# A change to a kernel

A Trainium2 kernel in Tile. Each change is traced through the code before it is run; then its result is given, and at the end why.

## The inputs

From the reference program:

~~~python
D_MODEL = 1024
BATCH = 1
SEQ = 512
DEPTH = 1
HEAD_DIM = 128
DSA_HEADS = 4
MOBA_HEADS = 4
IDX_HEADS = 8
IDX_DIM = 64
DSA_TOPK_MAX = 256
MOBA_BLOCK = 256
MOBA_TOPK = 3
D_FF = -(-8 * D_MODEL // 768) * 256
ROPE_THETA = 10000.0
EPS = 1e-6
NEG = -1e30
DSA_Q_BLOCK = 128
MOBA_Q_BLOCK = 32
DSA_W = DSA_HEADS * HEAD_DIM
MOBA_W = MOBA_HEADS * HEAD_DIM
IN_SIZES = (DSA_W, DSA_W, DSA_W, IDX_HEADS * IDX_DIM, IDX_DIM, IDX_HEADS,
            MOBA_W, MOBA_W, MOBA_W, D_MODEL, D_MODEL)
IN_W = sum(IN_SIZES)
N_MOD = 6
kernel_name = "hybrid_dsa_moba_gated_block"
_drawn_inputs = setup_inputs
def setup_inputs(seed: int = 0) -> dict:
    key = jax.random.key(seed)
    ks = jax.random.split(key, 16)
    f32 = jnp.float32
    def w(k, shape, fan_in):
        return jax.random.normal(k, shape, f32) * fan_in ** -0.5
    def gain(k, shape):
        return 1.0 + 0.02 * jax.random.normal(k, shape, f32)
    return {
        "x": jax.random.normal(ks[0], (BATCH, SEQ, D_MODEL), f32),
        "c": jax.random.normal(ks[1], (BATCH, D_MODEL), f32),
        "w_mod": w(ks[2], (DEPTH, D_MODEL, N_MOD * D_MODEL), D_MODEL),
        "b_mod": 0.02 * jax.random.normal(ks[3], (DEPTH, N_MOD * D_MODEL), f32),
        "g_mix_norm": gain(ks[4], (DEPTH, D_MODEL)),
        "g_ffn_norm": gain(ks[5], (DEPTH, D_MODEL)),
        "w_in": w(ks[6], (DEPTH, D_MODEL, IN_W), D_MODEL),
        "g_q_dsa": gain(ks[7], (DEPTH, HEAD_DIM)),
        "g_k_dsa": gain(ks[8], (DEPTH, HEAD_DIM)),
        "g_q_moba": gain(ks[9], (DEPTH, HEAD_DIM)),
        "g_k_moba": gain(ks[10], (DEPTH, HEAD_DIM)),
        "w_br_dsa": w(ks[11], (DEPTH, DSA_W, D_MODEL), DSA_W),
        "w_br_moba": w(ks[12], (DEPTH, MOBA_W, D_MODEL), MOBA_W),
        "w_out": w(ks[13], (DEPTH, D_MODEL, D_MODEL), D_MODEL),
        "w_gate_up": w(ks[14], (DEPTH, D_MODEL, 2 * D_FF), D_MODEL),
        "w_down": w(ks[15], (DEPTH, D_FF, D_MODEL), D_FF),
    }
def setup_inputs(seed=0):
    import zlib
    import numpy as np
    out = dict(_drawn_inputs(seed))
    spreads = {}
    factors = {'g_mix_norm': 7.535,
     'g_ffn_norm': 4.032,
     'g_q_dsa': 8.0,
     'g_k_dsa': 8.0,
     'g_q_moba': 8.0,
     'g_k_moba': 8.0}
    for name, (base, spread) in spreads.items():
        noise = np.random.default_rng([zlib.crc32(name.encode()), seed]).standard_normal(out[name].shape)
        drawn = base * np.exp(spread * noise) if base else spread * noise
        out[name] = __import__('jax').numpy.asarray(drawn.astype(out[name].dtype))
    for name, factor in factors.items():
        out[name] = (out[name] * factor).astype(out[name].dtype)
    return out
~~~

## The kernel

This version passes the check below. Parts that the changes do not touch are left out, as marked.

~~~python
from contextlib import ExitStack
import numpy as np
import concourse.bass as bass
import concourse.tile as tile
from concourse import mybir
from concourse.masks import make_identity
from concourse._compat import with_exitstack
F32 = mybir.dt.float32
F32R = mybir.dt.float32r
AF = mybir.ActivationFunctionType
ALU = mybir.AluOpType
AX = mybir.AxisListType
P = 128
S = 512
D = 1024
NT = S // P
NK = D // P
HD = 128
NH = 4
IH = 8
ID = 64
TOPK = 128
DFF = 2816
NF = DFF // P
EPS = 1e-6
NEG = -1e30
LOW = -3e38
SCALE = float(np.float32(HD) ** np.float32(-0.5))
IDX_SCALE = (IH ** -0.5) * (ID ** -0.5)
# ... lines 30 to 35 stand in the diff
def layer(ctx, tc, x, vecs, w_mod, w_in, g_q_dsa, g_k_dsa, g_q_moba, g_k_moba,
          w_br_dsa, w_br_moba, w_out, w_gate_up, w_down, cosh, sinh, cosi, sini, out):
    nc = tc.nc
    PS = bass.MemoryType.PSUM
    cp = ctx.enter_context(tc.tile_pool(name="cp", bufs=1))
    reg = ctx.enter_context(tc.tile_pool(name="reg", bufs=1))
    wp = ctx.enter_context(tc.tile_pool(name="wp", bufs=3))
    sm = ctx.enter_context(tc.tile_pool(name="sm", bufs=2))
    pp = ctx.enter_context(tc.tile_pool(name="pp", bufs=1, space=PS))
    NB = {"H": 4, "O": 4, "K": 4, "V": 2, "g": 16, "gu": 2, "s": 3, "pT": 2, "cg": 2}
    uid = [0]
    last_dma = [None]
    def t(tag, shape, dt=F32):
        uid[0] += 1
        return reg.tile(shape, dt, name=f"{tag}_{uid[0]}", tag=tag, bufs=NB[tag])
    def small(shape, dt=F32, bufs=4, tag=None):
        uid[0] += 1
        tag = tag or "m" + "_".join(str(v) for v in shape)
        return sm.tile(shape, dt, name=f"{tag}_{uid[0]}", tag=tag, bufs=bufs)
    NPB = {"acc": 4, "s": 2, "tr": 1, "pv": 1}
    def ps(tag, shape=(P, 512), dt=F32):
        uid[0] += 1
        return pp.tile(list(shape), dt, name=f"ps{tag}_{uid[0]}", tag="ps" + tag, bufs=NPB[tag])
    def split(hi, lo, src):
        nc.scalar.copy(hi, src)
        nc.vector.tensor_tensor(out=lo, in0=src, in1=hi.bitcast(F32), op=ALU.subtract)
    def mm3(acc, lh, ll, rh, rl, first, last):
        nc.tensor.matmul(acc, lh, rh, start=first, stop=False)
        nc.tensor.matmul(acc, lh, rl, start=False, stop=False)
        nc.tensor.matmul(acc, ll, rh, start=False, stop=last)
    def wchunk(parts, nk, width, hl=None, pri=True, eng=None):
        uid[0] += 1
        def body():
            st = wp.tile([P, nk, width], F32, name=f"st_{uid[0]}", tag="st")
            o = 0
            for src in parts:
                n = src.shape[1]
                last_dma[0] = nc.sync.dma_start(st[:, :, o:o + n], src.rearrange("(k p) n -> p k n", p=P))
                o += n
            if hl is None:
                h = wp.tile([P, nk, width], F32R, name=f"wh_{uid[0]}", tag="wh")
                l = wp.tile([P, nk, width], F32R, name=f"wl_{uid[0]}", tag="wl")
            else:
                h, l = hl
            nc.scalar.copy(h, st)
            (eng or nc.vector).tensor_tensor(out=l, in0=st, in1=h.bitcast(F32), op=ALU.subtract)
            return h, l
        if pri:
            with tc.high_priority():
                return body()
        return body()
    rows = t("pT", [72, P])
    nc.sync.dma_start(rows, vecs)
    wmv = w_mod.rearrange("(k p) n -> p k n", p=P)
    xv = x.rearrange("o (t p) d -> p (o t) d", p=P)
    def load_strip(k):
        strip = t("K", [P, 2, NK, P])
        for m in (1, 0):
            nc.sync.dma_start(strip[:, m], wmv[:, :, m * D + k * P:m * D + (k + 1) * P])
        return strip
    strips = [load_strip(0), load_strip(1)]
    xa = [t("O", [P, 2, D]) for _ in range(2)]
    for i in range(NT):
        nc.sync.dma_start(xa[i // 2][:, i % 2, :], xv[:, i, :])
    eye = t("pT", [P, P])
    one = cp.tile([P, 1], F32, name="one")
    mhalf = cp.tile([P, 4], F32, name="mhalf")
    cmask = cp.tile([P, S], F32, name="cmask")
    identr = cp.tile([P, P], F32R, name="identr")
    ident = identr.bitcast(F32)
    cols = cp.tile([P, 72], F32, name="cols")
    cs = cp.tile([P, NK], F32, name="cs")
    gmix, gffn, bm = cols[:, 8:16], cols[:, 16:24], cols[:, 24:72]
    bm1 = cp.tile([P, NK], F32, name="bm1")
    mcol = cp.tile([P, 48], F32, name="mcol")
    acol = cp.tile([P, 2, NK], F32, name="acol")
    ssx = cp.tile([P, NT], F32, name="ssx")
    Hh = [t("H", [P, 4, S], F32R) for _ in range(2)]
    Hl = [t("H", [P, 4, S], F32R) for _ in range(2)]
    def hk(k, a=0, b=S):
        return Hh[k // 4][:, k % 4, a:b], Hl[k // 4][:, k % 4, a:b]
    def rstd_of(ss, n, width):
        r = small([P, width])
        nc.gpsimd.tensor_scalar(r, ss, 1.0 / n, EPS, op0=ALU.mult, op1=ALU.add)
        nc.gpsimd.tensor_tensor(out=r, in0=r, in1=mhalf[:, :width], op=ALU.pow)
        return r
# ... lines 122 to 125 left out
    def first_group(k, wh, wl, between):
        hh, hl = hk(k)
        sls = [slice(i * P, (i + 1) * P) for i in range(NT)]
        for accs, ws, n, tiles in ((acc_k, slice(0, 512), 512, range(NT)),
                                   (acc_ia, slice(512, 832), N_IA, range(1, NT))):
            for i in tiles:
                nc.tensor.matmul(accs[i][:, :n], hh[:, sls[i]], wh[:, 0, ws], start=k == 0, stop=False)
                nc.tensor.matmul(accs[i][:, :n], hh[:, sls[i]], wl[:, 0, ws], start=False, stop=False)
            between()
            between = lambda: None
            for i in tiles:
                nc.tensor.matmul(accs[i][:, :n], hl[:, sls[i]], wh[:, 0, ws], start=False, stop=k == NK - 1)
    engines = {mybir.EngineType.PE, mybir.EngineType.Activation, mybir.EngineType.DVE, mybir.EngineType.Pool}
    with tc.manual_schedule(engines=engines):
        make_identity(nc, eye)
        nc.vector.memset(one, 1.0)
        nc.vector.memset(mhalf, -0.5)
        nc.vector.tensor_copy(identr, eye)
        pr = ps("tr", (P, 72))
        nc.tensor.transpose(pr, rows, ident[:72, :72])
        nc.vector.tensor_copy(cols, pr)
        nc.scalar.activation(cs, cols[:, 0:8], AF.Silu)
        nc.vector.tensor_scalar(bm1, bm[:, 8:16], 1.0, None, op0=ALU.add)
        nc.gpsimd.memset(cmask, 0.0)
        nc.gpsimd.affine_select(out=cmask, in_=cmask, pattern=[[-1, S]], compare_op=ALU.is_ge, fill=NEG,
                                base=S - P, channel_multiplier=1)
        pc = ps("tr", (P, 2))
        for m in (1, 0):
            for j in range(NK):
                nc.tensor.matmul(pc[:, m:m + 1], strips[0][:, m, j, :], cs[:, j:j + 1], start=j == 0,
                                 stop=j == NK - 1)
        junk = t("V", [P, D])
        xnT = [t("O", [P, 4, S]) for _ in range(2)]
        tags = ["tr", "pv", "s", "s"] + ["acc"] * 4
        sums = [None] * NK
        def add_up(k, j0, j1):
            if j0 == 0:
                sums[k] = t("gu", [P, 2, P])
            for j in range(j0, j1):
                for m in (1, 0):
                    dst = sums[k][:, m, :]
                    if j == 0:
                        nc.vector.tensor_scalar(dst, strips[k][:, m, 0, :], cs[:, 0:1], None, op0=ALU.mult)
                    else:
                        nc.vector.scalar_tensor_tensor(dst, strips[k][:, m, j, :], cs[:, j:j + 1], dst,
                                                       op0=ALU.mult, op1=ALU.add)
        shift_scale(0, pc)
        xps = [ps(g) for g in tags]
        for i in range(NT):
            xi = xa[i // 2][:, i % 2, :]
            nc.scalar.activation(junk, xi, AF.Square, accum_out=ssx[:, i:i + 1])
            r = rstd_of(ssx[:, i:i + 1], D, 1)
            nc.vector.tensor_scalar(xi, xi, r, None, op0=ALU.mult)
            for k in range(NK):
                nc.tensor.transpose(xps[k][:, i * P:(i + 1) * P], xi[:, k * P:(k + 1) * P], ident)
            add_up(1, 2 * i, 2 * i + 2)
        def modulate(k, src, eng):
            hf = t("s", [P, S])
            nc.scalar.activation(hf, src, AF.Identity, bias=mcol[:, k:k + 1], scale=acol[:, 0, k:k + 1])
            hh, hl = hk(k)
            nc.scalar.copy(hh, hf)
            eng.tensor_tensor(out=hl, in0=hf, in1=hh.bitcast(F32), op=ALU.subtract)
        def load_first(k):
            return wchunk([w_in[k * P:(k + 1) * P, C_KA:C_KA + 512], w_in[k * P:(k + 1) * P, C_QI:C_QI + N_IA]],
                          1, 832, pri=False, eng=nc.gpsimd)
        ws = [load_first(0)]
        strips.append(load_strip(2))
        for k in (4, 5):
            nc.vector.tensor_copy(xnT[1][:, k - 4, :], xps[k])
        modulate(0, xps[0], nc.vector)
        for k in (6, 7, 1, 2, 3):
            nc.scalar.copy(xnT[k // 4][:, k % 4, :], xps[k])
        acc_k = [ps("acc") for _ in range(NT)]
        acc_ia = [None] + [ps("pv"), ps("s"), ps("s")]
        for k in range(1, NK):
            ws.append(load_first(k))
            if k + 2 < NK:
                strips.append(load_strip(k + 2))
            pc = ps("tr", (P, 2))
            if k > 1:
                add_up(k, 2, NK)
            def sum_up():
                for m in (1, 0):
                    nc.tensor.matmul(pc[:, m:m + 1], sums[k][:, m, :], one, start=True, stop=True)
            first_group(k - 1, *ws[k - 1], sum_up)
            if k + 1 < NK:
                add_up(k + 1, 0, 2)
# ... lines 213 to 261 stand in the diff
    nc.gpsimd.dma_start(csi[:, 0], cosi.rearrange("(t p) d -> p t d", p=P))
# ... lines 263 to 343 stand in the diff
        cg = t("cg", [P, NT, HD])
        sg = t("cg", [P, NT, HD])
        hd = HD // 2
        gv = gb.rearrange("p (o d) -> p o d", o=1)
        nc.gpsimd.tensor_tensor(out=cg, in0=cosd, in1=gv.to_broadcast([P, NT, HD]), op=ALU.mult)
        nc.gpsimd.tensor_tensor(out=sg[:, :, 0:hd], in0=sind[:, :, 0:hd],
                                in1=gv[:, :, hd:].to_broadcast([P, NT, hd]), op=ALU.mult)
# ... lines 351 to 423 stand in the diff
            pg = ps("tr")
            for j in range(4):
                nc.tensor.matmul(pg[:, j * P:(j + 1) * P],
                                 mcol[:, j0 + half * 4 + j:j0 + half * 4 + j + 1].to_broadcast([P, P]), ident,
                                 start=True, stop=True)
            g = t("gu", [P, 512])
# ... lines 430 to 456 stand in the diff
                wh, wl = wchunk([wb[k2 * 256:(k2 + 1) * 256, half * 512:half * 512 + 512]], 2, 512)
                for kk in range(2):
                    k = 2 * k2 + kk
                    for f in range(4):
                        fs = slice(f * P, (f + 1) * P)
# ... lines 462 to 472 stand in the diff
    x1 = [t("V", [P, 2, D]) for _ in range(2)]
    for i in range(NT):
        nc.gpsimd.dma_start(x1[i // 2][:, i % 2, :], xv[:, i, :])
    def mk(k, i):
        sl = slice(i * P, (i + 1) * P)
        return Mh[k // 4][:, k % 4, sl], Ml[k // 4][:, k % 4, sl]
    def residual(acc, gt, i, half):
        hs = slice(half * 512, half * 512 + 512)
        tmp = t("s", [P, 512])
        nc.vector.tensor_tensor(out=tmp, in0=acc, in1=gt[half], op=ALU.mult)
        xs = x1[i // 2][:, i % 2, hs]
        nc.vector.tensor_tensor(out=xs, in0=xs, in1=tmp, op=ALU.add)
        return xs
    accs = [ps("acc") for _ in range(NT)]
    for k2 in range(NK // 2):
        wh, wl = wchunk([w_out[k2 * 256:(k2 + 1) * 256, 0:512]], 2, 512)
        for kk in range(2):
            k = 2 * k2 + kk
            for i in range(NT):
                mh, ml = mk(k, i)
                mm3(accs[i], mh, ml, wh[:, kk], wl[:, kk], k == 0, k == NK - 1)
    for i in range(NT):
        residual(accs[i], gtm, i, 0)
    wo = []
    for k in range(NK):
        hl = t("g", [P, 1, 512], F32R), t("g", [P, 1, 512], F32R)
        wo.append(wchunk([w_out[k * P:(k + 1) * P, 512:1024]], 1, 512, hl, pri=False))
    Gh = [t("H", [P, 4, S], F32R) for _ in range(2)]
    Gl = [t("H", [P, 4, S], F32R) for _ in range(2)]
    ss2 = cp.tile([P, NT, 2], F32, name="ss2")
    for i in range(NT):
        acc = ps("acc")
        for k in range(NK):
            mh, ml = mk(k, i)
            h, l = wo[k]
            mm3(acc, mh, ml, h[:, 0], l[:, 0], k == 0, k == NK - 1)
        residual(acc, gtm, i, 1)
        xr = x1[i // 2][:, i % 2, :]
        for half in range(2):
            junk = t("pT", [P, 512])
            nc.scalar.activation(junk, xr[:, half * 512:half * 512 + 512], AF.Square,
                                 accum_out=ss2[:, i, half:half + 1])
        sst = small([P, 1], tag="sst")
        nc.vector.tensor_tensor(out=sst, in0=ss2[:, i, 0:1], in1=ss2[:, i, 1:2], op=ALU.add)
        r = rstd_of(sst, D, 1)
        for half in range(2):
            xn = t("s", [P, 512])
            nc.vector.tensor_scalar(xn, xr[:, half * 512:half * 512 + 512], r, None, op0=ALU.mult)
            pt = ps("tr", (P, 4, P))
            for j in range(4):
                nc.tensor.transpose(pt[:, j, :], xn[:, j * P:(j + 1) * P], ident)
            hf = t("pT", [P, 4, P])
            for j in range(4):
                k = half * 4 + j
                nc.scalar.activation(hf[:, j, :], pt[:, j, :], AF.Identity, bias=mcol[:, 24 + k:25 + k],
# ... lines 528 to 534 stand in the diff
        accs = [ps(a) for a in tg]
        cg, cu = gi * 256, DFF + gi * 256
        def src(k0, n):
            rs = slice(k0 * P, (k0 + n) * P)
            return [w_gate_up[rs, cg:cg + 256], w_gate_up[rs, cu:cu + 256]]
        if gi == 0:
            w0 = []
            for k2 in range(NK // 2):
                w = t("O", [P, 2, 2, 512], F32R)
                w0.append(wchunk(src(2 * k2, 2), 2, 512, (w[:, 0], w[:, 1]), pri=False))
            for part in range(2):
                sl = slice(part * 256, part * 256 + 256)
                for k in range(NK):
                    for f in range(4):
                        fs = slice(f * P, (f + 1) * P)
                        mm3(accs[f][:, sl], w0[k // 2][0][:, k % 2, fs], w0[k // 2][1][:, k % 2, fs],
                            Gh[k // 4][:, k % 4, sl], Gl[k // 4][:, k % 4, sl], k == 0, k == NK - 1)
        else:
            for k2 in range(NK // 2):
                wh, wl = wchunk(src(2 * k2, 2), 2, 512)
                for kk in range(2):
                    k = 2 * k2 + kk
                    for f in range(4):
                        fs = slice(f * P, (f + 1) * P)
                        mm3(accs[f], wh[:, kk, fs], wl[:, kk, fs], Gh[k // 4][:, k % 4, :], Gl[k // 4][:, k % 4, :],
                            k == 0, k == NK - 1)
        if gi < 4:
            dst = [(t("g", [P, S], F32R), t("g", [P, S], F32R)) for _ in range(2)]
        else:
            b = t("K" if gi < 8 else "O", [P, 4, S], F32R)
            dst = [(b[:, 0, :], b[:, 1, :]), (b[:, 2, :], b[:, 3, :])]
        for f in range(2):
            sg = t("s", [P, S])
            nc.scalar.activation(sg, accs[f], AF.Silu)
# ... lines 569 to 574 stand in the diff
        hs = slice(half * 512, half * 512 + 512)
        for k2 in range(NF // 2):
            wh, wl = wchunk([w_down[k2 * 256:(k2 + 1) * 256, hs]], 2, 512)
            order = [(kk, i) for kk in range(2) for i in range(NT)]
            if k2 == NF // 2 - 1:
                order = [(kk, i) for i in range(NT) for kk in range(2)]
            for kk, i in order:
                k = 2 * k2 + kk
                sl = slice(i * P, (i + 1) * P)
                mm3(accs[i], act[k][0][:, sl], act[k][1][:, sl], wh[:, kk], wl[:, kk], k == 0, k == NF - 1)
        for i in range(NT):
            xs = residual(accs[i], gtf, i, half)
            nc.sync.dma_start(out.rearrange("o (t p) d -> p (o t) d", p=P)[:, i, hs], xs)
_INS = ["x", "vecs", "w_mod", "w_in", "g_q_dsa", "g_k_dsa", "g_q_moba",
        "g_k_moba", "w_br_dsa", "w_br_moba", "w_out", "w_gate_up", "w_down"]
_OUTS = [((1, S, D), "float32")]
def _rope(dim):
    inv = (10000.0 ** (-np.arange(0, dim, 2) / dim)).astype(np.float32)
    ang = np.arange(S, dtype=np.float32)[:, None] * inv[None, :]
    cos, sin = np.cos(ang), np.sin(ang)
    return (np.ascontiguousarray(np.concatenate([cos, cos], 1), dtype=np.float32),
            np.ascontiguousarray(np.concatenate([-sin, sin], 1), dtype=np.float32))
def kernel(**inputs):
    import concourse.bacc as _bacc
    from concourse.bass_utils import run_bass_kernel_spmd as _run
    nc = _bacc.Bacc("TRN2", target_bir_lowering=False, num_devices=1)
    arrays, args = {}, []
    feeds = []
    inputs["vecs"] = np.concatenate([np.asarray(inputs[n]).reshape(-1, P)
                                     for n in ("c", "g_mix_norm", "g_ffn_norm", "b_mod")])
    for name in _INS:
        a = np.ascontiguousarray(inputs[name])
        if name.startswith("w_"):
            a = a.reshape(a.shape[1:])
        feeds.append((name, a))
    for name, a in zip(("cosh", "sinh", "cosi", "sini"), _rope(HD) + _rope(ID)):
        feeds.append((name, a))
    for name, a in feeds:
        arrays[f"in_{name}_dram"] = a
        args.append(nc.dram_tensor(f"in_{name}_dram", a.shape, mybir.dt.from_np(a.dtype), kind="ExternalInput").ap())
    for i, (shape, dtype) in enumerate(_OUTS):
        dt = mybir.dt.from_np(np.dtype(dtype))
        args.append(nc.dram_tensor(f"out_{i}_dram", shape, dt, kind="ExternalOutput").ap())
# ... lines 618 to 622 left out
~~~

## The check

Each version is built for the chip and then run in the instruction-level simulator with its race detector on. The run must end, and the outputs must be finite and agree with the reference within bounds. A version can fail by a data race, a semaphore race, a deadlock, NaN or inf, wrong values, a read of memory that it has not written, or a refusal by the build. The simulator fills memory that was never written with NaN and refuses most reads of bytes that still belong to an earlier tile. Tile gives a tile its slot at its first write; tiles of one tag take their slots in the order in which the code first writes them, while other ready work may be reordered; a deadlock over slots is found when the kernel is built.

## Change 1, to the kernel above

~~~diff
--- before.py
+++ after.py
@@ -30,6 +30,7 @@
 C_QA, C_KA, C_VA, C_QI = 0, 512, 1024, 1536
 C_QB, C_KB, C_VB, C_GA, C_GB = 2120, 2632, 3144, 3656, 4680
 C_KI = 1856
+TOPK_STEP = (0, 3, 2, 2)
 N_IA = 320
 N_IB = 264
 @with_exitstack
@@ -213,49 +214,64 @@
             shift_scale(k, pc)
             modulate(k, xnT[k // 4][:, k % 4, :], nc.gpsimd)
         first_group(NK - 1, *ws[NK - 1], lambda: None)
-    def proj(col, n, accs, tiles=range(NT), mods=None):
-        for k2 in range(NK // 2):
-            wh, wl = wchunk([w_in[k2 * 256:(k2 + 1) * 256, col:col + n]], 2, n)
-            if mods is not None:
-                mod_step(mods + k2, last_dma[0])
-            for kk in range(2):
-                k = 2 * k2 + kk
-                hh, hl = hk(k)
-                for i in tiles:
-                    sl = slice(i * P, (i + 1) * P)
-                    mm3(accs[i][:, :n], hh[:, sl], hl[:, sl], wh[:, kk], wl[:, kk], k == 0, k == NK - 1)
-    mod_acc = {}
-    def mod_step(step, after):
-        half, k = divmod(step, NK)
-        base = 2 * D + half * 2048
-        if k == 0:
-            mod_acc[half] = t("O", [P, 2048])
-        acc = mod_acc[half]
-        ld = t("O", [P, 2048])
-        with tc.issue_after(after.ins):
-            nc.sync.dma_start(ld, w_mod[k * P:(k + 1) * P, base:base + 2048])
-        with tc.high_priority():
-            if k == 0:
-                nc.vector.tensor_scalar(acc, ld, cs[:, 0:1], None, op0=ALU.mult)
-            else:
-                nc.vector.scalar_tensor_tensor(acc, ld, cs[:, k:k + 1], acc, op0=ALU.mult, op1=ALU.add)
-        if k == NK - 1:
-            pc = ps("tr", (P, 16))
-            for j in range(16):
-                nc.tensor.matmul(pc[:, j:j + 1], acc[:, j * P:(j + 1) * P], one, start=True, stop=True)
-            j0 = 16 + half * 16
-            nc.vector.tensor_tensor(out=mcol[:, j0:j0 + 16], in0=pc, in1=bm[:, j0:j0 + 16], op=ALU.add)
-            if half:
-                nc.vector.tensor_scalar(acol[:, 1, :], mcol[:, 32:40], 1.0, None, op0=ALU.add)
-                nc.vector.tensor_tensor(out=acol[:, 1, :], in0=acol[:, 1, :], in1=gffn, op=ALU.mult)
-    def evac(accs):
-        raws = []
-        for i in range(NT):
-            raw = t("g", [P, NH, HD])
-            nc.scalar.copy(raw, accs[i].rearrange("p (h d) -> p h d", h=NH))
-            raws.append(raw)
-        return raws
-    raw_ka = evac(acc_k)
+    tasks = []
+    ready = set()
+    def step():
+        for g in list(tasks):
+            try:
+                next(g)
+            except StopIteration:
+                tasks.remove(g)
+    def wait(*flags):
+        while not all(f in ready for f in flags):
+            yield
+    def group(srcs, n, accs_of, mm, order, done):
+        accs = {}
+        nk = 2 * len(srcs)
+        chunks = []
+        for c, src in enumerate(srcs):
+            def unit(w, ks, js, last, c=c):
+                if not accs:
+                    accs.update(accs_of())
+                for a, b in ([(k, j) for j in js for k in ks] if last else [(k, j) for k in ks for j in js]):
+                    mm(accs[b], w[0][:, a], w[1][:, a], 2 * c + a, b, c == 0 and a == 0, 2 * c + a == nk - 1)
+                    if last and a == ks[-1]:
+                        done(b, accs[b])
+            last = c == len(srcs) - 1
+            h = (len(order) + 1) // 2
+            parts = [((0, 1), order[:h]), ((0, 1), order[h:])] if last else [((0,), order), ((1,), order)]
+            units = [lambda w, p=p, unit=unit, last=last: unit(w, p[0], p[1], last) for p in parts]
+            chunks.append((lambda src=src, n=n: wchunk(src, 2, n, pri=False), units))
+        return chunks
+    def drive(chunks, ahead=2, held=None):
+        ws = dict(held or {})
+        def load(c):
+            if c < len(chunks) and c not in ws:
+                ws[c] = chunks[c][0]()
+        for c in range(ahead):
+            load(c)
+        for c, (_, units) in enumerate(chunks):
+            for u, unit in enumerate(units):
+                unit(ws[c])
+                if u == 0:
+                    load(c + ahead)
+                step()
+            del ws[c]
+    def win(k2, col, n):
+        return [w_in[k2 * 256:(k2 + 1) * 256, col:col + n]]
+    def tok_mm(n):
+        def mm(acc, wh, wl, k, i, first, last):
+            hh, hl = hk(k)
+            sl = slice(i * P, (i + 1) * P)
+            mm3(acc[:, :n], hh[:, sl], hl[:, sl], wh, wl, first, last)
+        return mm
+    def feat_mm(rhs):
+        def mm(acc, wh, wl, k, f, first, last):
+            fs = slice(f * P, (f + 1) * P)
+            mm3(acc, wh[:, fs], wl[:, fs], *rhs(k), first, last)
+        return mm
+    def four(tag="acc"):
+        return lambda: {i: ps(tag) for i in range(4)}
     cosd = t("g", [P, NT, HD])
     sind = t("g", [P, NT, HD])
     csi = t("g", [P, 2, NT, ID])
@@ -263,81 +279,6 @@
     nc.gpsimd.dma_start(csi[:, 1], sini.rearrange("(t p) d -> p t d", p=P))
     nc.gpsimd.dma_start(cosd, cosh.rearrange("(t p) d -> p t d", p=P))
     nc.gpsimd.dma_start(sind, sinh.rearrange("(t p) d -> p t d", p=P))
-    qraw = [None]
-    for i in range(1, NT):
-        q = t("g", [P, 512])
-        nc.scalar.copy(q[:, 0:N_IA], acc_ia[i][:, :N_IA])
-        qraw.append(q)
-    acc_ib = [ps("acc") for _ in range(NT)]
-    proj(C_KI, N_IB, acc_ib)
-    kraw = t("g", [P, NT, 72])
-    for i in range(NT):
-        if i:
-            nc.scalar.copy(qraw[i][:, N_IA:], acc_ib[i][:, 0:192])
-        nc.scalar.copy(kraw[:, i, :], acc_ib[i][:, 192:264])
-    def rot(u, src, sin, heads, d, sin2=None):
-        hd = d // 2
-        nc.vector.tensor_tensor(out=u[:, :, 0:hd], in0=src[:, :, hd:d], in1=sin[:, :, 0:hd], op=ALU.mult)
-        nc.vector.tensor_tensor(out=u[:, :, hd:d], in0=src[:, :, 0:hd], in1=sin[:, :, hd:d], op=ALU.mult)
-    wi = cp.tile([P, NT, IH], F32, name="wi")
-    nc.vector.tensor_scalar(wi, kraw[:, :, 64:72], IDX_SCALE, None, op0=ALU.mult)
-    ku = t("gu", [P, NT, ID])
-    rot(ku, kraw[:, :, 0:ID], csi[:, 1], NT, ID)
-    kr = kraw[:, :, 0:ID]
-    nc.vector.tensor_tensor(out=kr, in0=kr, in1=csi[:, 0], op=ALU.mult)
-    nc.vector.tensor_tensor(out=kr, in0=kr, in1=ku, op=ALU.add)
-    kkh = t("g", [P, NT, 2, ID], F32R)
-    kkl = t("g", [P, NT, 2, ID], F32R)
-    for j in range(2):
-        nc.scalar.copy(kkh[:, :, j, :], kr)
-        nc.vector.tensor_tensor(out=kkl[:, :, j, :], in0=kr, in1=kkh[:, :, j, :].bitcast(F32), op=ALU.subtract)
-    kT = []
-    for src in (kkh, kkl):
-        pt = ps("tr", (P, NT, P), F32R)
-        for i in range(NT):
-            nc.tensor.transpose(pt[:, i, :], src[:, i].rearrange("p a d -> p (a d)"), identr)
-        dst = t("g", [P, S], F32R)
-        nc.scalar.copy(dst, pt.rearrange("p a d -> p (a d)").bitcast(F32))
-        kT.append(dst)
-    qiT = [None]
-    for i in range(1, NT):
-        qv = qraw[i].rearrange("p (h d) -> p h d", h=IH)
-        u = t("gu", [P, IH, ID])
-        rot(u, qv, csi[:, 1, i:i + 1, :].to_broadcast([P, IH, ID]), IH, ID)
-        nc.vector.tensor_tensor(out=qv, in0=qv, in1=csi[:, 0, i:i + 1, :].to_broadcast([P, IH, ID]), op=ALU.mult)
-        nc.vector.tensor_tensor(out=qv, in0=qv, in1=u, op=ALU.add)
-        pair = []
-        for hf in range(2):
-            ql = t("g", [P, 4, 2, ID], F32R)
-            split(ql[:, :, 0, :], ql[:, :, 1, :], qv[:, 4 * hf:4 * hf + 4, :])
-            pt = ps("tr", (P, 4, P), F32R)
-            for h in range(4):
-                nc.tensor.transpose(pt[:, h, :], ql[:, h].rearrange("p a d -> p (a d)"), identr)
-            dst = t("g", [P, 4, P], F32R)
-            nc.scalar.copy(dst, pt.bitcast(F32))
-            pair.append(dst)
-        qiT.append(pair)
-    bias = [cmask[:, 3 * P:]]
-    for i in range(1, NT):
-        w = (i + 1) * P
-        sc = cp.tile([P, w], F32, name=f"score{i}")
-        for h in range(IH):
-            lg = ps("s")
-            nc.tensor.matmul(lg[:, :w], qiT[i][h // 4][:, h % 4, :], kT[0][:, :w], start=True, stop=False)
-            nc.tensor.matmul(lg[:, :w], qiT[i][h // 4][:, h % 4, :], kT[1][:, :w], start=False, stop=True)
-            rl = t("s", [P, w])
-            nc.scalar.activation(rl, lg[:, :w], AF.Relu)
-            if h == 0:
-                nc.vector.tensor_scalar(sc, rl, wi[:, i, 0:1], None, op0=ALU.mult)
-            else:
-                nc.vector.scalar_tensor_tensor(sc, rl, wi[:, i, h:h + 1], sc, op0=ALU.mult, op1=ALU.add)
-        nc.vector.tensor_tensor(out=sc[:, i * P:], in0=sc[:, i * P:], in1=cmask[:, 3 * P:], op=ALU.add)
-        for rnd in range(TOPK // 8):
-            m8 = small([P, 8])
-            nc.vector.max(m8, sc)
-            nc.vector.match_replace(sc, m8, sc, LOW)
-        nc.vector.tensor_scalar(sc, sc, -2e38, NEG, op0=ALU.is_gt, op1=ALU.mult)
-        bias.append(sc)
     def gain_tables(g):
         gb = small([P, HD], bufs=1, tag="gain")
         nc.gpsimd.dma_start(gb, g.partition_broadcast(P))
@@ -351,73 +292,221 @@
         nc.gpsimd.tensor_tensor(out=sg[:, :, hd:], in0=sind[:, :, hd:],
                                 in1=gv[:, :, 0:hd].to_broadcast([P, NT, hd]), op=ALU.mult)
         return cg, sg
-    junk = cp.tile([P, HD], F32, name="junk")
-    def qk_post(raws, g):
-        cg, sg = gain_tables(g)
-        dst = t("K", [P, NH, S])
-        for i in range(NT):
-            raw = raws[i]
-            ss = small([P, NH])
-            for h in range(NH):
-                nc.scalar.activation(junk, raw[:, h, :], AF.Square, accum_out=ss[:, h:h + 1])
-            r = rstd_of(ss, HD, NH)
-            u = t("gu", [P, NH, HD])
-            rot(u, raw, sg[:, i:i + 1, :].to_broadcast([P, NH, HD]), NH, HD)
-            nc.vector.tensor_tensor(out=raw, in0=raw, in1=cg[:, i:i + 1, :].to_broadcast([P, NH, HD]), op=ALU.mult)
-            nc.vector.tensor_tensor(out=raw, in0=raw, in1=u, op=ALU.add)
-            nc.vector.tensor_tensor(out=raw, in0=raw, in1=r.unsqueeze(2).to_broadcast([P, NH, HD]), op=ALU.mult)
-            pt = ps("tr", (P, NH, P))
-            for h in range(NH):
-                nc.tensor.transpose(pt[:, h, :], raw[:, h, :], ident)
-            nc.scalar.copy(dst[:, :, i * P:(i + 1) * P], pt)
-        return dst
-    def v_post(accs):
-        v = t("V", [P, NT, 512])
-        for i in range(NT):
-            nc.scalar.copy(v[:, i, :], accs[i])
-        return v
-    def attention(qT, kTt, v, masks):
-        oh = t("O", [P, NH, S], F32R)
-        ol = t("O", [P, NH, S], F32R)
-        for i in range(NT):
+    def rope(src, cos, sin, heads, d):
+        u = t("gu", [P, heads, d])
+        hd = d // 2
+        nc.vector.tensor_tensor(out=u[:, :, 0:hd], in0=src[:, :, hd:d], in1=sin[:, :, 0:hd], op=ALU.mult)
+        nc.vector.tensor_tensor(out=u[:, :, hd:d], in0=src[:, :, 0:hd], in1=sin[:, :, hd:d], op=ALU.mult)
+        nc.vector.tensor_tensor(out=src, in0=src, in1=cos, op=ALU.mult)
+        nc.vector.tensor_tensor(out=src, in0=src, in1=u, op=ALU.add)
+    sqj = cp.tile([P, HD], F32, name="sqj")
+    posts = []
+    tabs = {}
+    qk = {}
+    def post(name, g, i, raw):
+        if i == 0:
+            tabs[name] = gain_tables(g)
+            qk[name] = t("K", [P, NH, S])
+        cg, sg = tabs[name]
+        ss = small([P, NH])
+        for h in range(NH):
+            nc.scalar.activation(sqj, raw[:, h, :], AF.Square, accum_out=ss[:, h:h + 1])
+        r = rstd_of(ss, HD, NH)
+        rope(raw, cg[:, i:i + 1, :].to_broadcast([P, NH, HD]), sg[:, i:i + 1, :].to_broadcast([P, NH, HD]), NH, HD)
+        yield
+        for h in range(NH):
+            nc.scalar.activation(raw[:, h, :], raw[:, h, :], AF.Copy, scale=r[:, h:h + 1])
+        yield
+        pt = ps("tr", (P, NH, P))
+        for h in range(NH):
+            nc.tensor.transpose(pt[:, h, :], raw[:, h, :], ident)
+        nc.scalar.copy(qk[name][:, :, i * P:(i + 1) * P], pt)
+        if i == NT - 1:
+            ready.add(name)
+    def run_posts():
+        live = []
+        while "posts" not in ready:
+            if posts and len(live) < 2:
+                live.append(posts.pop(0))
+            for g in list(live):
+                try:
+                    next(g)
+                except StopIteration:
+                    live.remove(g)
+            yield
+    def raw_done(name, g):
+        def done(i, acc):
+            raw = t("g", [P, NH, HD])
+            nc.scalar.copy(raw, acc.rearrange("p (h d) -> p h d", h=NH))
+            posts.append(post(name, g, i, raw))
+        return done
+    vals = {}
+    def v_done(name):
+        def done(i, acc):
+            if i == 0:
+                vals[name] = t("V", [P, NT, 512])
+            nc.scalar.copy(vals[name][:, i, :], acc)
+            if i == NT - 1:
+                ready.add(name)
+        return done
+    bias = {0: cmask[:, 3 * P:]}
+    qraw = {}
+    idx = {}
+    def ib_done(i, acc):
+        if i == 0:
+            idx["k"] = t("g", [P, NT, 72])
+        else:
+            nc.scalar.copy(qraw[i][:, N_IA:], acc[:, 0:192])
+        nc.scalar.copy(idx["k"][:, i, :], acc[:, 192:264])
+        if i == NT - 1:
+            ready.add("idx")
+    wi = cp.tile([P, NT, IH], F32, name="wi")
+    def index_task():
+        yield from wait("idx")
+        kraw = idx["k"]
+        kr = kraw[:, :, 0:ID]
+        nc.vector.tensor_scalar(wi, kraw[:, :, 64:72], IDX_SCALE, None, op0=ALU.mult)
+        rope(kr, csi[:, 0], csi[:, 1], NT, ID)
+        kk2 = [t("g", [P, NT, 2, ID], F32R) for _ in range(2)]
+        for j in range(2):
+            split(kk2[0][:, :, j, :], kk2[1][:, :, j, :], kr)
+        qv = {i: qraw[i].rearrange("p (h d) -> p h d", h=IH) for i in range(1, NT)}
+        def q_rope(i):
+            rope(qv[i], csi[:, 0, i:i + 1, :].to_broadcast([P, IH, ID]),
+                 csi[:, 1, i:i + 1, :].to_broadcast([P, IH, ID]), IH, ID)
+        ql = {}
+        def q_split(i):
+            ql[i] = [t("g", [P, 4, 2, ID], F32R) for _ in range(2)]
+            for hf in range(2):
+                split(ql[i][hf][:, :, 0, :], ql[i][hf][:, :, 1, :], qv[i][:, 4 * hf:4 * hf + 4, :])
+        qT = {}
+        def flip(src, n):
+            pt = ps("tr", (P, n, P), F32R)
+            for h in range(n):
+                nc.tensor.transpose(pt[:, h, :], src[:, h].rearrange("p a d -> p (a d)"), identr)
+            dst = t("g", [P, n, P], F32R)
+            nc.scalar.copy(dst, pt.bitcast(F32))
+            return dst
+        q_rope(1)
+        yield
+        kT = [flip(src, NT).rearrange("p a b -> p (a b)") for src in kk2]
+        q_split(1)
+        q_rope(2)
+        yield
+        for i in range(1, NT):
+            qT[i] = [flip(src, 4) for src in ql[i]]
+            if i + 1 < NT:
+                q_split(i + 1)
+            if i + 2 < NT:
+                q_rope(i + 2)
+            yield
             w = (i + 1) * P
-            sl = slice(i * P, (i + 1) * P)
-            for h in range(NH):
+            sc = cp.tile([P, w], F32, name=f"score{i}")
+            for h in range(IH):
+                lg = ps("s")
+                nc.tensor.matmul(lg[:, :w], qT[i][h // 4][:, h % 4, :], kT[0][:, :w], start=True, stop=False)
+                nc.tensor.matmul(lg[:, :w], qT[i][h // 4][:, h % 4, :], kT[1][:, :w], start=False, stop=True)
+                rl = t("s", [P, w])
+                nc.scalar.activation(rl, lg[:, :w], AF.Relu)
+                if h == 0:
+                    nc.vector.tensor_scalar(sc, rl, wi[:, i, 0:1], None, op0=ALU.mult)
+                else:
+                    nc.vector.scalar_tensor_tensor(sc, rl, wi[:, i, h:h + 1], sc, op0=ALU.mult, op1=ALU.add)
+                if h % 2:
+                    yield
+            nc.vector.tensor_tensor(out=sc[:, i * P:], in0=sc[:, i * P:], in1=cmask[:, 3 * P:], op=ALU.add)
+            bias[i] = sc
+            ready.add(f"score{i}")
+    def topk_task():
+        for i in range(1, NT):
+            yield from wait(f"score{i}")
+            sc = bias[i]
+            for rnd in range(TOPK // 8):
+                m8 = small([P, 8])
+                nc.vector.max(m8, sc)
+                nc.vector.match_replace(sc, m8, sc, LOW)
+                if rnd % TOPK_STEP[i] == TOPK_STEP[i] - 1:
+                    yield
+            nc.vector.tensor_scalar(sc, sc, -2e38, NEG, op0=ALU.is_gt, op1=ALU.mult)
+            ready.add(f"bias{i}")
+        ready.add("topk")
+    outs = {}
+    def attention_task():
+        queue = []
+        for br, need in ((0, ("qa", "ka", "va")), (1, ("qb", "kb", "vb"))):
+            for i in range(NT):
+                for h in range(NH):
+                    more = () if br or not i else (f"bias{i}",)
+                    queue.append((br, i, h, need + more))
+        stage1, stage2 = None, None
+        while queue or stage1 or stage2:
+            if stage2:
+                br, i, h, pT = stage2
+                sl = slice(i * P, (i + 1) * P)
+                v = vals["vb" if br else "va"]
+                o_ps = ps("pv", (P, P))
+                for j in range(i + 1):
+                    nc.tensor.matmul(o_ps, v[:, j, h * HD:(h + 1) * HD], pT[:, j * P:(j + 1) * P],
+                                     start=(j == 0), stop=(j == i))
+                split(outs[br][0][:, h, sl], outs[br][1][:, h, sl], o_ps)
+                if i == NT - 1 and h == NH - 1:
+                    ready.add(f"attn{br}")
+                stage2 = None
+            if stage1:
+                br, i, h, p = stage1
+                w = (i + 1) * P
+                pt = ps("tr")
+                for j in range(i + 1):
+                    nc.tensor.transpose(pt[:, j * P:(j + 1) * P], p[:, j * P:(j + 1) * P], ident)
+                pT = t("pT", [P, S])
+                nc.scalar.copy(pT[:, :w], pt[:, :w])
+                stage2 = (br, i, h, pT)
+                stage1 = None
+            if queue and all(f in ready for f in queue[0][3]):
+                br, i, h, _ = queue.pop(0)
+                if i == 0 and h == 0:
+                    outs[br] = [t("O", [P, NH, S], F32R) for _ in range(2)]
+                w = (i + 1) * P
+                sl = slice(i * P, (i + 1) * P)
+                q, k = (qk["qb"], qk["kb"]) if br else (qk["qa"], qk["ka"])
+                mask = cmask[:, (NT - 1 - i) * P:] if br else bias[i]
                 s_ps = ps("s")
-                nc.tensor.matmul(s_ps[:, :w], qT[:, h, sl], kTt[:, h, :w], start=True, stop=True)
+                nc.tensor.matmul(s_ps[:, :w], q[:, h, sl], k[:, h, :w], start=True, stop=True)
                 p = t("s", [P, S])
                 st = small([P, 4], tag="att")
                 mx, nm, z, rz = (st[:, q:q + 1] for q in range(4))
-                nc.vector.tensor_tensor_reduce(out=p[:, :w], in0=s_ps[:, :w], in1=masks[i], op0=ALU.add,
+                nc.vector.tensor_tensor_reduce(out=p[:, :w], in0=s_ps[:, :w], in1=mask, op0=ALU.add,
                                                op1=ALU.max, scale=1.0, scalar=LOW, accum_out=mx)
                 nc.vector.tensor_scalar(nm, mx, -SCALE, None, op0=ALU.mult)
                 nc.scalar.activation(p[:, :w], p[:, :w], AF.Exp, bias=nm, scale=SCALE, accum_out=z)
                 nc.vector.reciprocal(rz, z)
                 nc.vector.tensor_scalar(p[:, :w], p[:, :w], rz, None, op0=ALU.mult)
-                pt = ps("tr")
-                for j in range(i + 1):
-                    nc.tensor.transpose(pt[:, j * P:(j + 1) * P], p[:, j * P:(j + 1) * P], ident)
-                pT = t("pT", [P, S])
-                nc.scalar.copy(pT[:, :w], pt[:, :w])
-                o_ps = ps("pv", (P, P))
-                for j in range(i + 1):
-                    nc.tensor.matmul(o_ps, v[:, j, h * HD:(h + 1) * HD], pT[:, j * P:(j + 1) * P],
-                                     start=(j == 0), stop=(j == i))
-                split(oh[:, h, sl], ol[:, h, sl], o_ps)
-        return oh, ol
-    kaT = qk_post(raw_ka, g_k_dsa)
-    def group(col, mods=None):
-        accs = [ps("acc") for _ in range(NT)]
-        proj(col, 512, accs, mods=mods)
-        return accs
-    qaT = qk_post(evac(group(C_QA, 0)), g_q_dsa)
-    va = v_post(group(C_VA, 4))
-    oa = attention(qaT, kaT, va, bias)
-    qbT = qk_post(evac(group(C_QB, 8)), g_q_moba)
-    kbT = qk_post(evac(group(C_KB, 12)), g_k_moba)
-    vb = v_post(group(C_VB))
-    cm = [cmask[:, (NT - 1 - i) * P:] for i in range(NT)]
-    ob = attention(qbT, kbT, vb, cm)
+                stage1 = (br, i, h, p)
+            yield
+    def mod_columns(col0, width, tag, pace):
+        acc = t(tag, [P, width])
+        for k in range(NK):
+            ld = t(tag, [P, width])
+            with tc.issue_after(last_dma[0].ins):
+                nc.sync.dma_start(ld, w_mod[k * P:(k + 1) * P, col0:col0 + width])
+            for _ in range(pace):
+                yield
+            if k == 0:
+                nc.vector.tensor_scalar(acc, ld, cs[:, 0:1], None, op0=ALU.mult)
+            else:
+                nc.vector.scalar_tensor_tensor(acc, ld, cs[:, k:k + 1], acc, op0=ALU.mult, op1=ALU.add)
+        yield
+        n = width // P
+        pc = ps("tr", (P, n))
+        for j in range(n):
+            nc.tensor.matmul(pc[:, j:j + 1], acc[:, j * P:(j + 1) * P], one, start=True, stop=True)
+        j0 = col0 // P
+        nc.vector.tensor_tensor(out=mcol[:, j0:j0 + n], in0=pc, in1=bm[:, j0:j0 + n], op=ALU.add)
+    def mod_task():
+        yield from mod_columns(2 * D, 1536, "O", 2)
+        yield from mod_columns(2 * D + 1536, 1536, "O", 2)
+        nc.vector.tensor_scalar(acol[:, 1, :], mcol[:, 32:40], 1.0, None, op0=ALU.add)
+        nc.vector.tensor_tensor(out=acol[:, 1, :], in0=acol[:, 1, :], in1=gffn, op=ALU.mult)
     def gate_rows(j0):
         tiles = []
         for half in range(2):
@@ -430,27 +519,36 @@
             nc.scalar.copy(g, pg)
             tiles.append(g)
         return tiles
-    gates = []
-    for col in (C_GA, C_GB):
-        gl = []
+    gates = {}
+    def gate_done(j0):
+        def done(f, acc):
+            gates[j0 + f] = t("g", [P, S])
+            nc.scalar.copy(gates[j0 + f], acc)
+        return done
+    chunks = group([win(k2, C_KI, N_IB) for k2 in range(4)], N_IB, four(), tok_mm(N_IB), [0, 1, 2, 3], ib_done)
+    for col, done in ((C_QA, raw_done("qa", g_q_dsa)), (C_VA, v_done("va")), (C_QB, raw_done("qb", g_q_moba)),
+                      (C_KB, raw_done("kb", g_k_moba)), (C_VB, v_done("vb"))):
+        chunks += group([win(k2, col, 512) for k2 in range(4)], 512, four(), tok_mm(512), [0, 1, 2, 3], done)
+    for b, col in enumerate((C_GA, C_GB)):
         for half in range(2):
-            accs = [ps("acc") for _ in range(4)]
-            for k2 in range(NK // 2):
-                wh, wl = wchunk([w_in[k2 * 256:(k2 + 1) * 256, col + half * 512:col + half * 512 + 512]], 2, 512)
-                for kk in range(2):
-                    k = 2 * k2 + kk
-                    hh, hl = hk(k)
-                    for f in range(4):
-                        fs = slice(f * P, (f + 1) * P)
-                        mm3(accs[f], wh[:, kk, fs], wl[:, kk, fs], hh, hl, k == 0, k == NK - 1)
-            for f in range(4):
-                g = t("g", [P, S])
-                nc.scalar.copy(g, accs[f])
-                gl.append(g)
-        gates.append(gl)
+            chunks += group([win(k2, col + half * 512, 512) for k2 in range(4)], 512, four(), feat_mm(hk),
+                            [0, 1, 2, 3], gate_done(8 * b + 4 * half))
+    with tc.manual_schedule(engines=engines):
+        kd = raw_done("ka", g_k_dsa)
+        for i in range(NT):
+            kd(i, acc_k[i])
+            if i:
+                qraw[i] = t("g", [P, 512])
+                nc.scalar.copy(qraw[i][:, 0:N_IA], acc_ia[i][:, :N_IA])
+        tasks += [index_task(), topk_task(), attention_task(), run_posts(), mod_task()]
+        drive(chunks)
+        while not {"attn0", "attn1"} <= ready:
+            step()
+        ready.add("posts")
     Mh = [t("K", [P, 4, S], F32R) for _ in range(2)]
     Ml = [t("K", [P, 4, S], F32R) for _ in range(2)]
-    for br, (wb, (oh, ol)) in enumerate(((w_br_dsa, oa), (w_br_moba, ob))):
+    for br, wb in enumerate((w_br_dsa, w_br_moba)):
+        oh, ol = outs[br]
         for half in range(2):
             accs = [ps("acc") for _ in range(4)]
             for k2 in range(2):
@@ -462,11 +560,11 @@
                         mm3(accs[f], wh[:, kk, fs], wl[:, kk, fs], oh[:, k, :], ol[:, k, :], k == 0, k == 3)
             for f in range(4):
                 j = half * 4 + f
-                g = gates[br][j]
+                g = gates[8 * br + j]
                 nc.scalar.activation(g, g, AF.Sigmoid)
                 nc.vector.tensor_tensor(out=g, in0=accs[f], in1=g, op=ALU.mult)
                 if br:
-                    ga = gates[0][j]
+                    ga = gates[j]
                     nc.vector.tensor_tensor(out=ga, in0=ga, in1=g, op=ALU.add)
                     split(Mh[half][:, f, :], Ml[half][:, f, :], ga)
     gtm = gate_rows(16)
@@ -528,7 +626,6 @@
                                      scale=acol[:, 1, k:k + 1])
             sl = slice(i * P, (i + 1) * P)
             split(Gh[half][:, :, sl], Gl[half][:, :, sl], hf)
-    gtf = gate_rows(40)
     act = []
     for gi in range(NF // 2):
         tg = ["acc"] * 4 if gi % 2 == 0 else ["s", "s", "tr", "pv"]
@@ -569,6 +666,10 @@
             nc.vector.tensor_tensor(out=sg, in0=accs[2 + f], in1=sg, op=ALU.mult)
             split(dst[f][0], dst[f][1], sg)
             act.append(dst[f])
+        if gi == 1:
+            for _ in mod_columns(5 * D, D, "O", 0):
+                pass
+            gtf = gate_rows(40)
     for half in range(2):
         tg = ["s", "s", "tr", "pv"] if half == 0 else ["acc"] * 4
         accs = [ps(a) for a in tg]
~~~

### Trace

1. Hunks, in order.
- Constants: adds `TOPK_STEP = (0, 3, 2, 2)`.
- Removes `proj`, `mod_step`, `evac` and adds `step`, `wait`, `group`, `drive`, `tok_mm`, `feat_mm`, `four`: PSUM tag acc (4 banks), wp tags st/wh/wl (3 slots each).
- Removes the inline index path (g, gu, tr, s, `score{i}`).
- Adds `rope`, `post`, `run_posts`, `index_task`, `topk_task`, `attention_task`, `mod_columns`, `mod_task`: g 16, K 4, O 4, V 2, s 3, pT 2, gu 2, cg 2; banks tr 1, pv 1, s 2; `junk` becomes `sqj`.
- Gates become a dict, and the chunks and tasks run under a second `manual_schedule`.
- The branch projections read `outs[br]` and `gates[8 * br + j]`.
- `gtf` moves behind gi == 1 with its own `mod_columns(5 * D, D, "O", 0)`.

2. Python structure. `group` binds `c=c`, and the lambdas bind `p`, `unit`, `last`; `accs` is one dict per call. For a 4-chunk group nk = 8: start is true only at c=0, a=0, and stop only at index 7. In the last chunk pairs run j outer, k inner, so `done(b, ...)` follows a=1. Parts are (0,1) × [0,1] and (0,1) × [2,3]. Every (k, tile) pair occurs once. `feat_mm(hk)` expands to hh, hl, first, last, which matches `mm3`.

3. Clock. Each unit is followed by one `step()`, eight per group: IB 1-8, QA 9-16, VA 17-24, QB 25-32, KB 33-40, VB 41-48, gates 49-80. Within a step the order is index, topk, attention, posts, mod. PE, ACT, DVE and Pool follow code order, so a slot deadlock needs a first write made while `bufs` earlier tiles still have later accesses.

4. Weights. Chunks 0 and 1 load first; unit 0 of c runs, then `load(c + ahead)`. Live are c, c+1, c+2: three of three. Chunk c+3 comes after both units of c. No cycle.

5. Posts. ka0 stage A at step 1, B at 2, C at 3; ka1 A at 2, C at 4; ka2 A at 4; ka3 A at 5, C at 7. `ss` and `r` share tag m128_4 with 4 slots. Could a third stage A take an `r` still needed? ka2 A is at step 4, while ka0 and ka1 read theirs at 2 and 3. Closed. qa runs 15-21, qb 31-37, kb 39-45. `gain_tables` for qa at 15 reuses cg slots last read at step 5. K holds ka, qa, qb, kb: four of four, with the strips' readers all in the first block.

6. Tag g, 16 slots. Before driving: csi, cosd, sind, four ka raws, three qraw = 10. At unit 7 `idx["k"]` arrives with ka0-2 gone: 8 live. Step 8 adds two kk2: 3+3+1+2 = 9. Step 9 turns kk2 into kT and adds ql[1]. Step 10 makes qT[1] and ql[2], and csi ends after `q_rope(3)`, leaving 9. Units 15-16 add four qa raws to about 8. kT and the last qT end at step 24. cosd and sind are last read by kb's table at step 39. Gates take four tiles each at units 55-56, 63-64, 71-72 and 79-80: 16 tiles, unread until after the block. Does anything else in g live then? The last kb raw ends at step 45. Exactly 16 fit.

7. Tag O, 4 slots. In code order the mod accumulator lives beside one `ld` at a time, since the load of `ld` k+1 is written after the use of k. First half: loads at 1, 3, ..., 15, last add at step 17, matmuls at 18. Second half: last add at 34, finished at 35. `outs[0]` is first written by the split at step 26 (first item at 24, when `va` is ready). Live then: acc, ld3, two outs = 4; ld4 follows the add that frees ld3. If `outs[1]` came before step 35 the tag would overflow. Its first item needs `vb`, ready before step 48, so its split is at step 50. Then the four outs fill O. Closed by `("qb", "kb", "vb")` in the queue's needs.

8. Index and top-k. score1 is ready at step 15, score2 at 20, score3 at 25. i=1 yields at rounds 2, 5, 8, 11, 14 and ends at 20; i=2 ends at 28; i=3 ends at 36. `TOPK_STEP[0]` = 0 would divide by zero, but i starts at 1. `TOPK // 8` is the same 16 rounds on the same scores as in the removed lines, so the selected set is unchanged against DSA_TOPK_MAX 256. Is a half-finished bias read? The queue item needs `bias{i}`, which is set only after the final is_gt. i=3 of branch 0 starts at 36, with topk ahead of attention in that step.

9. Attention. Stage 2 runs, then stage 1, then the new score, so p (tag s) and pT each hold one live tile across a yield; `rl` adds one transient to s, 2 of 3. `st` is finished before the yield. Banks tr, pv, s are written and evacuated inside one resume, so no yield splits a tr user. Branch 0 items occupy 24-39, branch 1 items 48-63 with its last split at 65. The closing while loop ends at once. Mask widths: 512-(3-i)*128 = (i+1)*128, equal to w. V holds va and vb, two of two; `x1` comes after.

10. PSUM acc. acc_k and acc_ia are copied out before `drive` starts. Every next group's first matmul comes after four `done` copies in code order. In pc, 12 separate single matmuls with start=True share a bank. By the Trainium skill's PSUM page, first_mm clears bits, not data, and no column accumulates afterwards. Sound.

11. Values. `rope` writes u from the unscaled source, then src*cos, then adds: the old order. The r factor moves to ACT with `AF.Copy, scale=r[:, h:h + 1]`. The Trainium skill's page on ScalarE lets scale be a per-partition pointer, and Copy at the default bias leaves r times raw. r is written by Pool in stage A. ACT and DVE touch no PSUM with narrow dtypes. kk2[0] holds the high part twice and kk2[1] the low part, as kkh and kkl did.

12. Modulation columns. 2*D gives j0 = 16, n = 12: 16..27. 3584 gives j0 = 28: 28..39. `acol` reads 32:40, the FFN bias reads 24..31 and gtm reads 16..23: all written. 5*D gives j0 = 40, n = 8: 40..47, before `gate_rows(40)`. At gi == 1, w0's four O tiles are past their reads, tr (accs[2]) was read at f=0, and gtm's two gu tiles ended with the last half-1 residual. Later b tiles use O three times. With pace 0 the generator still yields once, and the for loop drains it.

13. Space. `sqj` replaces `junk` at equal size, and O tiles of 1536 are below the 2048 already held. No growth.

14. Weighing. No fault followed from the steps. The riskiest new accesses are the first write of `outs[1]` in O, closed by the needs on `vb` against mod_task ending at step 35, and the sixteenth gate in g, closed by the last kb raw ending at step 45. The remaining doubt is a build rule on Copy with a pointer scale, or the unprinted scheduler behaviour for SP. The forecast is a pass.

Verdict before the run: it passes the check (chance of passing: 86 in 100).

### Result

The version passed the check.

## Why change 1 passed

A near version deadlocked:

~~~text
DeadlockException: Deadlock detected!
Tile wh_892_6067 (needed by I-6069, InstTensorCopy from kernel.py::81) is waiting for a slot of tag 'wh' of pool 'wp' (bufs=3); all of that tag's slots are held by wh_889_5977, wh_890_6007, wh_891_6037.
Tile st_895_6155 (needed by I-6156, InstDMACopy from kernel.py::74) is waiting for a slot of tag 'st' of pool 'wp' (bufs=3); all of that tag's slots are held by st_892_6065, st_893_6095, st_894_6125.
Tile O_871_5922 (needed by I-5925, InstTensorScalarPtr from kernel.py::495) is waiting for a slot of tag 'O' of pool 'reg' (bufs=4); all of that tag's slots are held by O_846_5633, O_857_5772, O_868_5911, O_872_5923.
[cut]
~~~

From that version to this one:

~~~diff
--- before.py
+++ after.py
@@ -667,7 +667,8 @@
             split(dst[f][0], dst[f][1], sg)
             act.append(dst[f])
-    for _ in mod_columns(5 * D, D, "O", 0):
-        pass
-    gtf = gate_rows(40)
+        if gi == 1:
+            for _ in mod_columns(5 * D, D, "O", 0):
+                pass
+            gtf = gate_rows(40)
     for half in range(2):
         tg = ["s", "s", "tr", "pv"] if half == 0 else ["acc"] * 4
~~~

The place most exposed is tag O (four slots) around `mod_columns(5 * D, D, "O", 0)`, which needs two slots at once: `acc` and one `ld`. In this version it runs under `if gi == 1`. The four `w0` tiles are last read by the gi 0 matmuls, and no `b` tile uses O before gi 8, since gi 4 to 7 take K. Two of four slots suffice, and they are free again before gi 8, 9 and 10 take three.

The near version ran the call after the gi loop. Three `b` tiles were then live until the second `w_down` half: 3 + `acc` + `ld` = 5 against 4. The message fits: O_871, needed by a `InstTensorScalarPtr`, waits while O_846, O_857, O_868 and O_872 hold the slots. These are likely the three `b` tiles, then `acc` waiting with its `ld` in the last slot. `acc` feeds `pc` in tag tr, then `gate_rows(40)`. The first `w_down` half needs the tr bank and `gtf`, so the readers that would free the `b` tiles never finish. The waiting wh and st tiles follow from that.

The deciding rule, slots held until the last access and per-tag first writes in code order, comes from the stated check and the message.

The trace in hindsight. Step 12 decided the place the near version exposes: "w0's four O tiles are past their reads", with "Later b tiles use O three times". Recounting gives 2 of 4 slots at gi 1 and three `b` tiles for gi 8, 9 and 10. It did not add 3 + 2 for a later call, which shows why the position matters, and step 14 named `outs[1]` and the sixteenth gate as riskiest instead. Those counts also hold on recount: adds end at step 34, `outs[1]` is first split at step 50, and g reaches 16. The run settles step 14's doubts on Copy with a pointer scale in the build and on SP scheduling in the build and simulator; a chip is not run.

To carry over. When a helper that takes an accumulator and a load tile from a shared tag is moved, count that tag's live tiles at the new position, including tiles kept for a later phase whose evacuation needs the helper's result.
